# Schedule of the per-head norm multiplies (q and k tiles) inside the short-convolution loop of the projection stage

A Trainium2 kernel in raw Bass, reviewed for correctness before it was run.

## The reference

~~~python
import jax, jax.numpy as jnp
from jax import lax
import numpy as np
D_MODEL = 1024
BATCH = 1
SEQ = 512
DEPTH = 1
SC_WIDTH = 512
SC_GROUPS = 4
SC_KERNEL = 3
DN_HEADS = 8
DN_DK = 64
DN_DV = 64
DN_KEY = DN_HEADS * DN_DK
DN_VAL = DN_HEADS * DN_DV
DN_CONV = 4
DN_CHUNK = 64
PEER_HEADS = 8
PEER_NKEYS = 128
PEER_EXPERTS = PEER_NKEYS * PEER_NKEYS
PEER_QDIM = 256
PEER_HALF = PEER_QDIM // 2
PEER_TOPK = 16
PEER_BLOCK = 128
NORM_EPS = 1e-6
IN_SIZES = (SC_WIDTH, SC_WIDTH, SC_WIDTH, DN_KEY, DN_KEY, DN_VAL, DN_VAL,
            DN_HEADS, DN_HEADS, D_MODEL, D_MODEL)
IN_COLS = 3 * SC_WIDTH + 2 * DN_KEY + 2 * DN_VAL + 2 * DN_HEADS + 2 * D_MODEL
kernel_name = "hybrid_conv_deltanet_peer_block"
def rmsnorm(x, w):
    xf = x.astype(jnp.float32)
    y = xf * lax.rsqrt(jnp.mean(xf * xf, axis=-1, keepdims=True) + NORM_EPS)
    return (y * w.astype(jnp.float32)).astype(x.dtype)
def l2norm(x):
    return x * lax.rsqrt(jnp.sum(x * x, axis=-1, keepdims=True) + NORM_EPS)
def split_cols(t, sizes):
    outs, start = [], 0
    for s in sizes:
        outs.append(t[..., start:start + s])
        start += s
    return outs
def causal_dwconv(x, w):
    K = w.shape[0]
    T = x.shape[1]
    xp = jnp.pad(x, ((0, 0), (K - 1, 0), (0, 0)))
    acc = xp[:, 0:T] * w[0]
    for k in range(1, K):
        acc = acc + xp[:, k:k + T] * w[k]
    return acc
def gated_delta_rule(q, k, v, g, beta):
    B, T, H, dk = q.shape
    dv = v.shape[-1]
    C = DN_CHUNK
    n = T // C
    def to_chunks(t):
        return jnp.moveaxis(t.reshape((B, n, C) + t.shape[2:]), 3, 1)
    qc, kc, vc, gc, bc = (to_chunks(t) for t in (q, k, v, g, beta))
    G = jnp.cumsum(gc, axis=-1)
    incl = jnp.tril(jnp.ones((C, C), dtype=bool))
    strict = jnp.tril(jnp.ones((C, C), dtype=bool), -1)
    diff = G[..., :, None] - G[..., None, :]
    decay = jnp.where(incl, jnp.exp(jnp.where(incl, diff, 0.0)), 0.0)
    kb = kc * bc[..., None]
    vb = vc * bc[..., None]
    L = jnp.einsum('bhnid,bhnjd->bhnij', kb, kc) * jnp.where(strict, decay, 0.0)
    eye = jnp.eye(C, dtype=L.dtype)
    rhs = jnp.concatenate([vb, kb * jnp.exp(G)[..., None]], axis=-1)
    sol = lax.linalg.triangular_solve(eye + L, rhs, left_side=True, lower=True,
                                      unit_diagonal=True)
    u, w = sol[..., :dv], sol[..., dv:]
    a_qk = jnp.einsum('bhnid,bhnjd->bhnij', qc, kc) * decay
    qg = qc * jnp.exp(G)[..., None]
    kdec = kc * jnp.exp(G[..., -1:] - G)[..., None]
    glast = jnp.exp(G[..., -1])
    xs = tuple(jnp.moveaxis(t, 2, 0) for t in (u, w, qg, a_qk, kdec, glast))
    def step(S, inp):
        u_n, w_n, qg_n, a_n, kd_n, gl_n = inp
        v_new = u_n - jnp.einsum('bhck,bhkv->bhcv', w_n, S)
        o = jnp.einsum('bhck,bhkv->bhcv', qg_n, S) + jnp.einsum('bhij,bhjv->bhiv', a_n, v_new)
        S = S * gl_n[..., None, None] + jnp.einsum('bhck,bhcv->bhkv', kd_n, v_new)
        return S, o
    S0 = jnp.zeros((B, H, dk, dv), dtype=q.dtype)
    _, o = lax.scan(step, S0, xs)
    return o.transpose(1, 0, 3, 2, 4).reshape(B, T, H, dv)
def token_mixer(h, w_in, sc_conv_w, dn_conv_w, dn_a_log, dn_dt_bias, dn_out_norm,
                w_sc_out, w_dn_out, w_mix_out):
    B, T, _ = h.shape
    proj = h @ w_in
    (sc_b, sc_c, sc_x, dn_q, dn_k, dn_v, dn_z, dn_a, dn_b,
     gate_sc, gate_dn) = split_cols(proj, IN_SIZES)
    br_sc = (sc_b * causal_dwconv(sc_c * sc_x, sc_conv_w)) @ w_sc_out
    qkv = jax.nn.silu(causal_dwconv(jnp.concatenate([dn_q, dn_k, dn_v], axis=-1), dn_conv_w))
    q, k, v = split_cols(qkv.astype(jnp.float32), (DN_KEY, DN_KEY, DN_VAL))
    q = l2norm(q.reshape(B, T, DN_HEADS, DN_DK)) * (DN_DK ** -0.5)
    k = l2norm(k.reshape(B, T, DN_HEADS, DN_DK))
    v = v.reshape(B, T, DN_HEADS, DN_DV)
    beta = jax.nn.sigmoid(dn_b.astype(jnp.float32))
    g = -jnp.exp(dn_a_log.astype(jnp.float32)) * jax.nn.softplus(
        dn_a.astype(jnp.float32) + dn_dt_bias.astype(jnp.float32))
    o = gated_delta_rule(q, k, v, g, beta)
    z = dn_z.astype(jnp.float32).reshape(B, T, DN_HEADS, DN_DV)
    o = (rmsnorm(o, dn_out_norm) * jax.nn.silu(z)).astype(h.dtype).reshape(B, T, DN_VAL)
    br_dn = o @ w_dn_out
    merged = jax.nn.sigmoid(gate_sc) * br_sc + jax.nn.sigmoid(gate_dn) * br_dn
    return merged @ w_mix_out
def peer(h, w_q, sub_keys, u_tab, v_tab):
    B, T, D = h.shape
    K = PEER_TOPK
    q = (h @ w_q).reshape(B, T, PEER_HEADS, 2, PEER_HALF)
    s = jnp.einsum('bthpd,hpnd->bthpn', q, sub_keys).astype(jnp.float32)
    v1, i1 = lax.top_k(s[..., 0, :], K)
    v2, i2 = lax.top_k(s[..., 1, :], K)
    cand = (v1[..., :, None] + v2[..., None, :]).reshape(B, T, PEER_HEADS, K * K)
    cidx = (i1[..., :, None] * PEER_NKEYS + i2[..., None, :]).reshape(B, T, PEER_HEADS, K * K)
    top_s, pos = lax.top_k(cand, K)
    eidx = jnp.take_along_axis(cidx, pos, axis=-1)
    gates = jax.nn.softmax(top_s, axis=-1)
    E = PEER_HEADS * K
    eidx = eidx.reshape(B, T, E)
    gates = gates.reshape(B, T, E).astype(h.dtype)
    nb = T // PEER_BLOCK
    def blk(t):
        return jnp.moveaxis(t.reshape((B, nb, PEER_BLOCK) + t.shape[2:]), 1, 0)
    def expert_block(args):
        hb, ib, gb = args
        u = jnp.take(u_tab, ib, axis=0)
        act = jax.nn.gelu(jnp.einsum('btd,bted->bte', hb, u), approximate=False)
        vv = jnp.take(v_tab, ib, axis=0)
        return jnp.einsum('bte,bted->btd', gb * act, vv)
    out = lax.map(expert_block, (blk(h), blk(eidx), blk(gates)))
    return jnp.moveaxis(out, 0, 1).reshape(B, T, D)
def setup_inputs(seed: int = 0) -> dict:
    key = jax.random.key(seed)
    ks = jax.random.split(key, 24)
    D = D_MODEL
    nrm = jax.random.normal
    f32 = jnp.float32
    dt = jnp.exp(jax.random.uniform(ks[9], (DEPTH, DN_HEADS), f32,
                                    np.log(1e-3).astype(np.float32), np.log(1e-1).astype(np.float32)))
    return {
        "x": nrm(ks[0], (BATCH, SEQ, D), f32),
        "c": nrm(ks[1], (BATCH, D), f32),
        "w_ada": nrm(ks[2], (DEPTH, D, 6 * D), f32) * (0.5 * D ** -0.5),
        "b_ada": nrm(ks[3], (DEPTH, 6 * D), f32) * 0.01,
        "norm_pre_mix": 1.0 + 0.05 * nrm(ks[4], (DEPTH, D), f32),
        "norm_post_mix": 1.0 + 0.05 * nrm(ks[5], (DEPTH, D), f32),
        "w_in_mix": nrm(ks[6], (DEPTH, D, IN_COLS), f32) * D ** -0.5,
        "sc_conv_w": nrm(ks[7], (DEPTH, SC_KERNEL, SC_WIDTH), f32) * SC_KERNEL ** -0.5,
        "dn_conv_w": nrm(ks[8], (DEPTH, DN_CONV, 2 * DN_KEY + DN_VAL), f32) * DN_CONV ** -0.5,
        "dn_a_log": jnp.log(jax.random.uniform(ks[10], (DEPTH, DN_HEADS), f32, 1.0, 16.0)),
        "dn_dt_bias": dt + jnp.log(-jnp.expm1(-dt)),
        "dn_out_norm": 1.0 + 0.05 * nrm(ks[11], (DEPTH, DN_DV), f32),
        "w_sc_out": nrm(ks[12], (DEPTH, SC_WIDTH, D), f32) * SC_WIDTH ** -0.5,
        "w_dn_out": nrm(ks[13], (DEPTH, DN_VAL, D), f32) * DN_VAL ** -0.5,
        "w_mix_out": nrm(ks[14], (DEPTH, D, D), f32) * D ** -0.5,
        "norm_pre_ffn": 1.0 + 0.05 * nrm(ks[15], (DEPTH, D), f32),
        "norm_post_ffn": 1.0 + 0.05 * nrm(ks[16], (DEPTH, D), f32),
        "peer_w_q": nrm(ks[17], (DEPTH, D, PEER_HEADS * PEER_QDIM), f32) * D ** -0.5,
        "peer_sub_keys": nrm(ks[18], (DEPTH, PEER_HEADS, 2, PEER_NKEYS, PEER_HALF), f32) * PEER_HALF ** -0.5,
        "peer_u": nrm(ks[19], (PEER_EXPERTS, D), f32) * D ** -0.5,
        "peer_v": nrm(ks[20], (PEER_EXPERTS, D), f32) * (PEER_HEADS * PEER_TOPK) ** -0.5,
    }
def reference(x, c, w_ada, b_ada, norm_pre_mix, norm_post_mix, w_in_mix, sc_conv_w,
              dn_conv_w, dn_a_log, dn_dt_bias, dn_out_norm, w_sc_out, w_dn_out, w_mix_out,
              norm_pre_ffn, norm_post_ffn, peer_w_q, peer_sub_keys, peer_u, peer_v):
    for l in range(DEPTH):
        mod = jax.nn.silu(c) @ w_ada[l] + b_ada[l]
        sh1, sc1, gt1, sh2, sc2, gt2 = jnp.split(mod[:, None, :], 6, axis=-1)
        h = rmsnorm(x, norm_pre_mix[l]) * (1.0 + sc1) + sh1
        y = token_mixer(h, w_in_mix[l], sc_conv_w[l], dn_conv_w[l], dn_a_log[l],
                        dn_dt_bias[l], dn_out_norm[l], w_sc_out[l], w_dn_out[l], w_mix_out[l])
        x = x + gt1 * rmsnorm(y, norm_post_mix[l])
        h = rmsnorm(x, norm_pre_ffn[l]) * (1.0 + sc2) + sh2
        y = peer(h, peer_w_q[l], peer_sub_keys[l], peer_u, peer_v)
        x = x + gt2 * rmsnorm(y, norm_post_ffn[l])
    return x
_drawn_inputs = setup_inputs
def setup_inputs(seed=0):
    import zlib
    import numpy as np
    out = dict(_drawn_inputs(seed))
    spreads = {}
    factors = {'norm_post_ffn': 4.041}
    for name, (base, spread) in spreads.items():
        noise = np.random.default_rng([zlib.crc32(name.encode()), seed]).standard_normal(out[name].shape)
        drawn = base * np.exp(spread * noise) if base else spread * noise
        out[name] = __import__('jax').numpy.asarray(drawn.astype(out[name].dtype))
    for name, factor in factors.items():
        out[name] = (out[name] * factor).astype(out[name].dtype)
    return out
~~~

## The kernel before

This version deadlocked:

~~~text
DeadlockException: Deadlock detected!
simulate(): machine quiescent with 18 timeline(s) still parked — deadlock:
  core 0 I-1104: parked on SemWait { wait: SyncWait { sync_type: semaphore, id: 114, ant_name: Some("w_hi_ready"), wait_mode: sem_ge_imm, wait_value: Some(26), wait_reg: None }, receive_overhead_ns: 35 }
  core 0 I-1106: parked on DeviceAcquire { device: Engine { engine: Pool, component: WAIT_STAGE }, role: OTHER, parts: DeviceParts { mask: 65535, mode: 0 } }
  core 0 I-1108: parked on DeviceAcquire { device: Engine { engine: Pool, component: WAIT_STAGE }, role: OTHER, parts: DeviceParts { mask: 65535, mode: 0 } }
  core 0 I-1336: parked on SemWait { wait: SyncWait { sync_type: semaphore, id: 119, ant_name: Some("tile_done"), wait_mode: sem_ge_imm, wait_value: Some(24), wait_reg: None }, receive_overhead_ns: 4 }
  core 0 I-1693: parked on SemWait { wait: SyncWait { sync_type: semaphore, id: 120, ant_name: Some("raw_ready"), wait_mode: sem_ge_imm, wait_value: Some(24), wait_reg: None }, receive_overhead_ns: 7 }
  core 0 I-1695: parked on DeviceAcquire { device: Engine { engine: DVE, component: WAIT_STAGE }, role: OTHER, parts: DeviceParts { mask: 65535, mode: 0 } }
  core 0 I-1697: parked on DeviceAcquire { device: Engine { engine: DVE, component: WAIT_STAGE }, role: OTHER, parts: DeviceParts { mask: 65535, mode: 0 } }
  core 0 I-1699: parked on DeviceAcquire { device: Engine { engine: DVE, component: WAIT_STAGE }, role: OTHER, parts: DeviceParts { mask: 65535, mode: 0 } }
[cut]
~~~

Parts that the change does not touch are left out, as marked.

~~~python
from contextlib import ExitStack
import numpy as np
import concourse.bass as bass
from concourse import mybir
F32 = mybir.dt.float32
F32R = mybir.dt.float32r
U32 = mybir.dt.uint32
ALU = mybir.AluOpType
ACT = mybir.ActivationFunctionType
AX = mybir.AxisListType
P = 128
T = 512
D = 1024
TT = T // P
KT = D // P
H, DK = 8, 64
HJ = H // 2
CH = 64
EPS = 1e-6
MOD = 6 * KT
SH1, SC1, GT1, SH2, SC2, GT2 = (KT * n for n in range(6))
N_SC, N_QKV, N_Z = 12, 12, 4
N_PROJ = N_SC + N_QKV + N_Z
NEG = -1e30
PH, TOPK, NKEYS = 8, 16, 128
AB = 32 + H
TB = 32
ND = 3
TD = ND * P
EXP_TILES = NKEYS
NS = PH * TOPK
R = 4
G = 4
U_HEAD, U_MID, U_TAIL, U_UNITS = 8, 2, 2, (0, 1, 2, 4, 5, 6)
U_ITER = len(U_UNITS)
NR = TD // (2 * TB)
N_RETR = U_MID + PH * U_HEAD + U_TAIL
N_EARLY = N_RETR + NR * U_ITER
DOT_HEAD, DOT_ITER = 8, 8
U_DONE = PH * DOT_HEAD + NR * DOT_ITER
OWN_GELU = 8
# ... lines 42 to 90 left out
def program(nc, a, out, spill, acts):
    widths = constants()[0]
    starts = {n: sum(list(widths.values())[:i]) for i, n in enumerate(widths)}
    with ExitStack() as top:
        def sb(ctx, name, shape, dt=F32):
            return ctx.enter_context(nc.sbuf_tensor(name, shape, dt))
        def sem(ctx, name):
            return ctx.enter_context(nc.semaphore(name))
        bank = [top.enter_context(nc.psum_tensor(f"bank{i}", [P, 512], F32)) for i in range(8)]
        cst = sb(top, "cst", [P, sum(widths.values())])
        C = {n: cst[:, at:at + widths[n]] for n, at in starts.items()}
# ... lines 102 to 113 left out
        with ExitStack() as mix:
            env["zT"] = sb(mix, "zT", [P, HJ, T])
            env["scT"] = sb(mix, "scT", [P, HJ, T])
            with ExitStack() as delta:
                env["qkvT"] = sb(delta, "qkvT", [P, 12, T])
                env["small"] = small = sb(delta, "small", [H, 8 * P + T])
                env["sel_head"] = small[:, 0:4 * P].rearrange("h (n m) -> h n m", n=H)
# ... lines 121 to 156 left out
def project_stage(nc, a, env):
    g = env
    bank, C, mod, norms, stat, eps = g["bank"], g["C"], g["mod"], g["norms"], g["stat"], g["eps"]
    x_tok, h_hi, h_lo, qkvT, zT, scT = (g[n] for n in ("x_tok", "h_hi", "h_lo", "qkvT", "zT", "scT"))
    rows, cols, e_kd, e_g, be_g, neg_sel = (g[n] for n in ("decay_rows", "decay_cols", "e_kd", "e_g", "be_g", "neg_sel"))
    sel_head, carry = g["sel_head"], g["carry"]
    sb, sem = g["sb"], g["sem"]
    AR = 4
    NA, NA1 = MOD, SC1 + KT
    WR = 4
    Q0, S0, Z0 = 0, N_QKV, N_QKV + N_SC
    with ExitStack() as ctx:
# ... lines 169 to 194 left out
        (ada_used, hi_ready, lo_ready, ab_hi, ab_lo, ab_done, tile_done, raw_ready, raw_used, conv_done, silu_done, sq_done, ss_done, norm_done,
         inv_done, spread_done, unit_done, conv_chain, cols_turned, exped, last_v) = (sem(ctx, n) for n in (
             "ada_used", "w_hi_ready", "w_lo_ready", "ab_hi_ready", "ab_lo_ready", "ab_done", "tile_done", "raw_ready", "raw_used", "conv_done",
             "silu_done", "square_done", "square_sum_done", "norm_done", "norm_inverted", "norm_spread", "unit_done", "conv_chain",
             "cols_turned", "gates_exped", "p_last"))
        V = Steps(sem(ctx, "p_vector"), ["pads", "eps"]
                  + ["rstd"] + [f"xn{t}" for t in range(TT)] + ["mod1", "scale_p", "scale1"] + [f"lo{k}" for k in range(KT)]
                  + ["a_bias", "a_max", "a_neg", "a_min", "b_plus", "beta", "softplus", "g", "G", "G_left", "cols", "pads_u", "be_g"])
        A = Steps(sem(ctx, "p_scalar"), ["c_silu"] + [f"sq{t}" for t in range(TT)] + ["std"] + [x for k in range(KT) for x in (f"h{k}", f"hi{k}")])
        E = Steps(sem(ctx, "p_tensor"), [f"xT{k}" for k in range(KT)])
        xT_ps = bank
        ab_ps, proj_ps, ss_ps, spread_ps = bank[0], bank[1:5], bank[5], bank[6:8]
        with nc.Block() as block:
            @block.sync
# ... lines 209 to 235 left out
            def _(pe):
# ... lines 237 to 249 left out
                for n in range(N_PROJ):
# ... lines 251 to 268 left out
                    if 16 <= n < 24:
                        m = n - 16
                        if m == 0:
                            pe.wait_ge(inv_done, 1)
                        if m >= 2:
                            pe.wait_ge(unit_done, m - 1)
                        nc.tensor.matmul(spread_ps[m % 2][:], sel16[:, m * P:(m + 1) * P], nrm[:], start=True, stop=True).then_inc(spread_done, 1)
            @block.gpsimd
            def _(pool):
                pool.wait_ge(ab_hi, 1)
                nc.gpsimd.tensor_tensor(wab_lo, w_ab[:], wab_hi.bitcast(F32), ALU.subtract).then_inc(ab_lo, 1)
                for n in range(N_PROJ):
                    pool.wait_ge(hi_ready, n + 1)
                    nc.gpsimd.tensor_tensor(w_lo[:, n % 2], wring[:, n % WR], w_hi[:, n % 2].bitcast(F32), ALU.subtract).then_inc(lo_ready, 1)
            @block.scalar
            def _(act):
                act.wait_ge(s_c, 16)
                nc.scalar.activation(c_row[:], c_row[:], ACT.Silu).then_inc(*A.step("c_silu"))
                act.wait_ge(s_x, 16 * TT)
                for t in range(TT):
                    nc.scalar.activation(xn[:, t * D:(t + 1) * D], x_tok[:, t, :], ACT.Square, accum_out=stat[:, 0, t:t + 1]).then_inc(*A.step(f"sq{t}"))
                act.wait_ge(*A.after(f"sq{TT - 1}"))
                act.wait_ge(*V.after("eps"))
                nc.scalar.activation(stat[:, 1, :], stat[:, 0, :], ACT.Sqrt, bias=eps[:], scale=1.0 / D).then_inc(*A.step("std"))
                def split(n):
                    act.wait_ge(s_w[n % WR], 16 * (n // WR) + 16)
                    nc.scalar.activation(w_hi[:, n % 2], wring[:, n % WR], ACT.Copy).then_inc(hi_ready, 1)
                act.wait_ge(s_wab, 16)
                nc.scalar.activation(wab_hi, w_ab[:], ACT.Copy).then_inc(ab_hi, 1)
                for n in range(2):
                    split(n)
                act.wait_ge(*V.after("scale1"))
                for k in range(KT):
                    act.wait_ge(*E.after(f"xT{k}"))
                    if k >= 2:
                        act.wait_ge(*V.after(f"lo{k - 2}"))
                    nc.scalar.activation(h_raw[:, k % 2], xT_ps[k][:], ACT.Identity, bias=mod[:, SH1 + k:SH1 + k + 1],
                                         scale=scale1[:, k:k + 1]).then_inc(*A.step(f"h{k}"))
                    act.wait_ge(*A.after(f"h{k}"))
                    nc.scalar.activation(h_hi[:, k, :], h_raw[:, k % 2], ACT.Copy).then_inc(*A.step(f"hi{k}"))
                def silu(n):
                    act.wait_ge(conv_done, n + 1)
                    nc.scalar.activation(qkvT[:, n, :], acc[:, n % 2, :], ACT.Silu).then_inc(silu_done, 1)
                    if n < 8:
                        act.wait_ge(silu_done, n + 1)
                        if n >= 2:
                            act.wait_ge(ss_done, n - 1)
                        nc.scalar.activation(sq[:, n % 2, :], qkvT[:, n, :], ACT.Square).then_inc(sq_done, 1)
                act.wait_ge(ab_done, 1)
                nc.scalar.activation(rows[:, 1, :], ab_ps[32:32 + H, :], ACT.Exp, scale=-1.0).then_inc(exped, 1)
                nc.scalar.activation(exp_a[:], g["a_log"][:], ACT.Exp).then_inc(exped, 1)
                act.wait_ge(*V.after("a_min"))
                nc.scalar.activation(ga[:, 2, :], ga[:, 2, :], ACT.Exp).then_inc(exped, 1)
                act.wait_ge(exped, 3)
                nc.scalar.activation(ga[:, 2, :], ga[:, 2, :], ACT.Ln, bias=1.0).then_inc(exped, 1)
                for n in range(N_PROJ):
                    act.wait_ge(tile_done, n + 1)
                    if n < Z0:
                        if n >= WR:
                            act.wait_ge(raw_used, n - WR + 1)
                        nc.scalar.activation(raw[:, n % WR, 3:3 + T], proj_ps[n % WR][:], ACT.Copy).then_inc(raw_ready, 1)
                    else:
                        nc.scalar.activation(zT[:, n - Z0, :], proj_ps[n % WR][:], ACT.Silu).then_inc(raw_ready, 1)
                    if n + 2 < N_PROJ:
                        split(n + 2)
                    if 1 <= n <= N_QKV:
                        silu(n - 1)
                    if n == N_QKV:
                        act.wait_ge(ss_done, 8)
                        nc.scalar.activation(nrm[:], ss_ps[0:2 * H, :], ACT.Sqrt, bias=eps[0:2 * H]).then_inc(norm_done, 1)
                        act.wait_ge(*V.after("cols"))
                        nc.scalar.activation(e_kd[:], cols[:, 2], ACT.Exp).then_inc(exped, 1)
                        nc.scalar.activation(e_g[:], cols[:, 0], ACT.Exp).then_inc(exped, 1)
            @block.vector
            def _(dve):
                nc.vector.memset(raw[:, :, 0:3], 0.0).then_inc(*V.step("pads"))
                nc.vector.memset(eps[:], EPS).then_inc(*V.step("eps"))
                def mod_column(n):
                    dve.wait_ge(s_ada[n % AR], 16 * (n // AR + 1))
                    nc.vector.scalar_tensor_tensor(ada[:, n % AR], ada[:, n % AR], 1.0, c_row[:], ALU.mult, ALU.mult,
                                                   accum_out=mod[:, n:n + 1]).then_inc(ada_used, 1)
                dve.wait_ge(*A.after("c_silu"))
                for n in range(AR):
                    mod_column(n)
                dve.wait_ge(*A.after("std"))
                nc.vector.reciprocal(stat[:, 2, :], stat[:, 1, :]).then_inc(*V.step("rstd"))
                dve.wait_ge(*V.after("rstd"))
                for t in range(TT):
                    nc.vector.tensor_scalar(xn[:, t * D:(t + 1) * D], x_tok[:, t, :], stat[:, 2, t:t + 1], None, ALU.mult).then_inc(*V.step(f"xn{t}"))
                for n in range(AR, NA1):
                    mod_column(n)
                dve.wait_ge(ada_used, NA1)
                dve.wait_ge(s_small, 16 * 9)
                nc.vector.tensor_tensor(mod[:, SH1:SC1 + KT], mod[:, SH1:SC1 + KT], b_ada[:, SH1:SC1 + KT], ALU.add).then_inc(*V.step("mod1"))
                dve.wait_ge(*V.after("mod1"))
                nc.vector.tensor_scalar(scale1[:], mod[:, SC1:SC1 + KT], 1.0, None, ALU.add).then_inc(*V.step("scale_p"))
                dve.wait_ge(*V.after("scale_p"))
                nc.vector.tensor_tensor(scale1[:], scale1[:], norms[:, 0, :], ALU.mult).then_inc(*V.step("scale1"))
                for k in range(KT):
                    dve.wait_ge(*A.after(f"hi{k}"))
                    nc.vector.tensor_tensor(h_lo[:, k, :], h_raw[:, k % 2], h_hi[:, k, :].bitcast(F32), ALU.subtract).then_inc(*V.step(f"lo{k}"))
                nc.vector.tensor_scalar(neg_sel[:], sel_head[:, :, 0:1].rearrange("h n o -> h (n o)"), -1.0, None, ALU.mult)
                dve.wait_ge(*E.after(f"xT{KT - 1}"))
                dve.wait_ge(ab_done, 1)
                nc.vector.tensor_scalar(ga[:, 0, :], ab_ps[0:H, :], g["dt_bias"][:], None, ALU.add).then_inc(*V.step("a_bias"))
                dve.wait_ge(*V.after("a_bias"))
                nc.vector.tensor_scalar(ga[:, 1, :], ga[:, 0, :], 0.0, None, ALU.max).then_inc(*V.step("a_max"))
                nc.vector.tensor_scalar(ga[:, 2, :], ga[:, 0, :], -1.0, None, ALU.mult).then_inc(*V.step("a_neg"))
                dve.wait_ge(*V.after("a_neg"))
                nc.vector.tensor_tensor(ga[:, 2, :], ga[:, 0, :], ga[:, 2, :], ALU.min).then_inc(*V.step("a_min"))
                n_chain = 0
                def convolve(n):
                    c0 = 3 * n
                    dve.wait_ge(raw_ready, n + 1)
                    nc.vector.tensor_scalar(conv[:, 0, :], raw[:, n % WR, 3:3 + T], dn_w[:, n, 3:4], None, ALU.mult).then_inc(conv_chain, 1)
                    for k in (2, 1):
                        dve.wait_ge(conv_chain, c0 + 3 - k)
                        nc.vector.scalar_tensor_tensor(conv[:, 3 - k, :], raw[:, n % WR, k:k + T], dn_w[:, n, k:k + 1], conv[:, 2 - k, :],
                                                       ALU.mult, ALU.add).then_inc(conv_chain, 1)
                    dve.wait_ge(conv_chain, c0 + 3)
                    if n >= 2:
                        dve.wait_ge(silu_done, n - 1)
                    nc.vector.scalar_tensor_tensor(acc[:, n % 2, :], raw[:, n % WR, 0:T], dn_w[:, n, 0:1], conv[:, 2, :],
                                                   ALU.mult, ALU.add).then_inc(conv_done, 1)
                    dve.wait_ge(conv_done, n + 1)
                    dve.sem_inc(raw_used, 1)
                for n in range(N_QKV):
                    for m in range(2):
                        mod_column(NA1 + 2 * n + m)
                    convolve(n)
                    if n == 0:
                        dve.wait_ge(exped, 4)
                        nc.vector.tensor_scalar(rows[:, 1, :], rows[:, 1, :], 1.0, None, ALU.add).then_inc(*V.step("b_plus"))
                        dve.wait_ge(*V.after("b_plus"))
                        nc.vector.reciprocal(rows[:, 1, :], rows[:, 1, :]).then_inc(*V.step("beta"))
                    if n == 1:
                        nc.vector.tensor_tensor(ga[:, 0, :], ga[:, 1, :], ga[:, 2, :], ALU.add).then_inc(*V.step("softplus"))
                        dve.wait_ge(*V.after("softplus"))
                        nc.vector.tensor_scalar(ga[:, 1, :], ga[:, 0, :], exp_a[:], -1.0, ALU.mult, ALU.mult).then_inc(*V.step("g"))
                        dve.wait_ge(*V.after("g"))
                        nc.vector.tensor_tensor_scan(rows[:, 0, :], carry, ga[:, 1, :], 0.0, ALU.mult, ALU.add).then_inc(*V.step("G"))
                        dve.wait_ge(*V.after("G"))
                        by_chunk = rows[:, 0, :].rearrange("h (n c) -> h n c", c=CH)
                        nc.vector.tensor_tensor(rows[:, 2, :].rearrange("h (n c) -> h n c", c=CH), by_chunk[:, :, CH - 1:CH].to_broadcast([H, T // CH, CH]),
                                                by_chunk, ALU.subtract).then_inc(*V.step("G_left"))
                    if n == 8:
                        dve.wait_ge(cols_turned, 1)
                        nc.vector.tensor_copy(cols[:].rearrange("p a t h -> p (a t h)"), bank[0][:, 0:3 * TT * H]).then_inc(*V.step("cols"))
                n_chain = 3 * N_QKV
                dve.wait_ge(*V.after("G_left"))
                nc.vector.memset(upad[:, 0:2], 0.0).then_inc(*V.step("pads_u"))
                units = 0
                for j in range(N_SC // 3):
                    c, x, b = (S0 + 3 * j + m for m in range(3))
                    for m in range(2):
                        mod_column(NA1 + 2 * N_QKV + 2 * j + m)
                    dve.wait_ge(raw_ready, x + 1)
                    nc.vector.tensor_tensor(upad[:, 2:2 + T], raw[:, c % WR, 3:3 + T], raw[:, x % WR, 3:3 + T], ALU.mult).then_inc(raw_used, 2)
                    dve.wait_ge(raw_used, x + 1)
                    if j == 0:
                        dve.wait_ge(*V.after("pads_u"))
                    nc.vector.tensor_scalar(conv[:, 0, :], upad[:, 2:2 + T], sc_w[:, j, 2:3], None, ALU.mult).then_inc(conv_chain, 1)
                    for k in (1, 0):
                        n_chain += 1
                        dve.wait_ge(conv_chain, n_chain)
                        nc.vector.scalar_tensor_tensor(conv[:, 2 - k, :], upad[:, k:k + T], sc_w[:, j, k:k + 1], conv[:, 1 - k, :],
                                                       ALU.mult, ALU.add).then_inc(conv_chain, 1)
                    n_chain += 1
                    dve.wait_ge(conv_chain, n_chain)
                    if j == 0:
                        dve.wait_ge(norm_done, 1)
                        nc.vector.reciprocal(nrm[:], nrm[:]).then_inc(inv_done, 1)
                    dve.wait_ge(raw_ready, b + 1)
                    nc.vector.tensor_tensor(scT[:, j, :], conv[:, 2, :], raw[:, b % WR, 3:3 + T], ALU.mult).then_inc(raw_used, 1)
                    if j == 0:
                        dve.wait_ge(exped, 6)
                        nc.vector.tensor_tensor(be_g[:], e_g[:], cols[:, 1], ALU.mult).then_inc(*V.step("be_g"))
                    for m in range(units, (0, 2, 4, 8)[j]):
                        dve.wait_ge(spread_done, m + 1)
                        nc.vector.tensor_tensor(qkvT[:, m, :], qkvT[:, m, :], spread_ps[m % 2][:], ALU.mult).then_inc(unit_done, 1)
                    units = (0, 2, 4, 8)[j]
                dve.wait_ge(ada_used, NA)
                nc.vector.tensor_tensor(mod[:, GT1:MOD], mod[:, GT1:MOD], b_ada[:, GT1:MOD], ALU.add).then_inc(last_v, 1)
def delta_stage(nc, a, env):
    g_ = env
    bank, C, eps = g_["bank"], g_["C"], g_["eps"]
    qkvT, zT = g_["qkvT"], g_["zT"]
    rows, cols, e_kd, e_g, be_g, neg_sel = (g_[n] for n in ("decay_rows", "decay_cols", "e_kd", "e_g", "be_g", "neg_sel"))
    sel_head, sel_pair, carry = g_["sel_head"], g_["sel_pair"], g_["carry"]
    sb, sem = g_["sb"], g_["sem"]
    G2 = range(2)
    with ExitStack() as ctx:
        g_row = sb(ctx, "decay_row", [H, P])
        g_heads = sb(ctx, "decay_by_head", [H, H, P])
        dec = sb(ctx, "decay", [P, 2, HJ, CH])
        decT = sb(ctx, "decayT", [P, 2, HJ, CH])
        kbT = sb(ctx, "kbT", [P, HJ, P])
        qgT = sb(ctx, "qgT", [P, HJ, P])
        egT = sb(ctx, "egT", [P, HJ, P])
        kdec = sb(ctx, "kdec", [P, H, DK])
        rw = sb(ctx, "rhs_w", [P, H, DK])
        rv = sb(ctx, "rhs_v", [P, H, DK])
        L, LT = (sb(ctx, n, [P, HJ, CH]) for n in ("L", "LT"))
        aT = sb(ctx, "attnT", [P, 2, HJ, CH])
        W = {(n, g): sb(ctx, f"{n}_{g}", [P, HJ, CH]) for g in G2
             for n in ("A", "AT", "CT", "B", "BT", "PT", "QT")}
        u = sb(ctx, "u", [P, 2, HJ, DK])
        wT = sb(ctx, "wT", [P, HJ, P])
        qkv = sb(ctx, "qkv_tile", [P, 12, P])
        S = sb(ctx, "state", [P, HJ, DK])
        Sd = sb(ctx, "state_decayed", [P, HJ, DK])
        vn = sb(ctx, "v_new", [P, 2, HJ, DK])
        oS = sb(ctx, "o_state", [P, 2, HJ, DK])
        o = sb(ctx, "o", [P, 2, HJ, DK])
        on = sb(ctx, "o_normed", [P, HJ, 2, DK])
        ost = sb(ctx, "o_stat", [P, 3, H])
        pre_v = ["S0"]
        loop_v = ["pre0", "preT0", "pre1", "preT1", "kb", "kdec", "rw", "rv", "qg"]
        for g in G2:
            loop_v += [f"L{g}", f"LT{g}", f"aT{g}"]
        levels_v = ["P1", "P2", "P3", "P4", "MT", "Q1", "TT"]
        loop_v += [f"{x}{g}" for x in levels_v for g in G2] + ["u0", "u1"]
        for c in G2:
            loop_v += [f"Sd{c}", f"vn{c}0", f"vn{c}1", f"S{c}", f"o{c}"]
        loop_v += ["osq", "oss", "ostd", "on", "oT"]
        loop_a = ["egT"] + [f"{x}{g}" for g in G2 for x in ("dec", "decT")]
        loop_a += [f"{x}{g}" for x in ["A2", "A2T", "A4", "A4T", "A8", "P", "M", "M2"] for g in G2] + ["wT0", "wT1"]
        loop_a += ["oi00", "oi01", "oi10", "oi11", "ostd"]
        loop_p = ["tile"] + [f"{x}{g}" for g in G2 for x in ("near", "nearT", "farT")] + ["row"]
        loop_e = ["grow0", "grow1", "betaT", "GT", "kX", "vX"] + [f"{x}{g}" for g in G2 for x in ("kk", "kkT", "qk")]
        loop_e += [f"{x}{g}" for x in ["A2", "A2T", "A4", "A4T", "PA2", "A8", "PA4", "PA8", "P", "M", "MT", "M2", "Q1", "TT"] for g in G2]
        loop_e += ["u0", "u1", "wT"]
        for c in G2:
            loop_e += [f"wS{c}0", f"wS{c}1", f"oi{c}0", f"oi{c}1", f"dS{c}", f"oa{c}"]
        loop_e += ["oT"]
        sv, sa, se, spl = (sem(ctx, f"dn_{n}") for n in ("vector", "scalar", "tensor", "pool"))
        V0 = Steps(sv, pre_v)
        V, A, E = Steps(sv, loop_v, len(pre_v)), Steps(sa, loop_a), Steps(se, loop_e)
        Q0, Q = Steps(spl, ["row"]), Steps(spl, loop_p, 1)
        held = sem(ctx, "held")
        def flat(t):
            return t.rearrange("p j m -> p (j m)")
        def mask(name):
            return C[name].unsqueeze(1).to_broadcast([P, HJ, CH])
        def b4(n):
            return bank[n][:].rearrange("p (j m) -> p j m", j=HJ)
        def c4(n):
            return bank[n][:, 0:HJ * CH].rearrange("p (j m) -> p j m", j=HJ)
        RC = tuple(slice(CH * c, CH * c + CH) for c in range(2))
        with nc.Block() as block:
            @block.scalar
            def _(act):
                with act.Fori(0, TT) as tt:
                    act.wait_ge(*E.after("GT", tt))
                    nc.scalar.activation(flat(egT[:]), bank[3][:], ACT.Exp).then_inc(*A.step("egT"))
                    for g in G2:
                        for d, v, name in ((dec, "pre", "dec"), (decT, "preT", "decT")):
                            act.wait_ge(*V.after(f"{v}{g}", tt))
                            nc.scalar.activation(flat(d[:, g]), flat(d[:, g]), ACT.Exp).then_inc(*A.step(f"{name}{g}"))
                    def take(name, dst, src, g):
                        act.wait_ge(*E.after(f"{name}{g}", tt))
                        nc.scalar.activation(flat(dst[:]), bank[src][:, 0:HJ * CH], ACT.Copy).then_inc(*A.step(f"{name}{g}"))
                    b0 = (4, 7)
                    b1 = (5, 0)
                    for name, dst, bs in (("A2", "B", b0), ("A2T", "BT", b1), ("A4", "A", b0), ("A4T", "AT", b1), ("A8", "B", b0),
                                          ("P", "BT", b0), ("M", "A", b1), ("M2", "B", b0)):
                        for g in G2:
                            if name == "A4T":
                                act.wait_ge(*V.after(f"P1{g}", tt))
                            take(name, W[dst, g], bs[g], g)
                    act.wait_ge(*E.after("wT", tt))
                    for c in G2:
                        nc.scalar.activation(wT[:, :, RC[c]], c4((2, 1)[c]), ACT.Copy).then_inc(*A.step(f"wT{c}"))
                    for c in G2:
                        r = slice(CH * c, CH * c + CH)
                        for g in G2:
                            act.wait_ge(*E.after(f"oi{c}{g}", tt))
                            nc.scalar.activation(oS[r, g], bank[5 + g][r, 0:HJ * DK], ACT.Copy).then_inc(*A.step(f"oi{c}{g}"))
                    act.wait_ge(*V.after("oss", tt))
                    nc.scalar.activation(ost[:, 1, :], ost[:, 0, :], ACT.Sqrt, bias=eps[:], scale=1.0 / DK).then_inc(*A.step("ostd"))
            @block.gpsimd
            def _(pool):
                def by_head(at):
                    nc.gpsimd.tensor_copy(g_row[:], rows[:, 0, at])
                    return nc.gpsimd.tensor_tensor(g_heads[:], rows[:, 0, at].unsqueeze(1).to_broadcast([H, H, P]),
                                                   neg_sel[:].unsqueeze(2).to_broadcast([H, H, P]), ALU.mult)
                by_head(slice(0, P)).then_inc(*Q0.step("row"))
                with pool.Fori(0, TT) as tt:
                    pool.wait_ge(*V.after("oT", tt, 1))
                    nc.gpsimd.tensor_copy(qkv[:], qkvT[:, :, bass.ds(tt * P, P)]).then_inc(*Q.step("tile"))
                    for g in G2:
                        pool.wait_ge(*V.after(f"L{g}", tt))
                        nc.gpsimd.tensor_tensor(W["A", g][:], L[:], mask("neg_near"), ALU.mult).then_inc(*Q.step(f"near{g}"))
                        pool.wait_ge(*V.after(f"LT{g}", tt))
                        nc.gpsimd.tensor_tensor(W["AT", g][:], LT[:], mask("neg_nearT"), ALU.mult).then_inc(*Q.step(f"nearT{g}"))
                        nc.gpsimd.tensor_tensor(W["CT", g][:], LT[:], mask("neg_farT"), ALU.mult).then_inc(*Q.step(f"farT{g}"))
                    by_head(bass.ds((tt * P + P) % T, P)).then_inc(*Q.step("row"))
            @block.tensor
            def _(pe):
                with pe.Fori(0, TT) as tt:
                    tok = bass.ds(tt * P, P)
                    pe.wait_ge(*V.after("oT", tt, 1))
                    def group(name, n, products, transpose=False):
                        for j in range(HJ):
                            lhs, rhs = products(j)
                            if transpose:
                                last = nc.tensor.transpose(bank[n][:, j * P:(j + 1) * P], lhs, C["ident"])
                            else:
                                last = nc.tensor.matmul(bank[n][:, j * P:(j + 1) * P], lhs, rhs, start=True, stop=True)
                        last.then_inc(*E.step(name))
                    def by_chunk(name, n, products):
                        for j in range(HJ):
                            for r in RC:
                                lhs, rhs = products(j, r)
                                dst = bank[n][r, j * CH:(j + 1) * CH]
                                last = nc.tensor.matmul(dst, lhs, rhs, start=True, stop=True)
                        last.then_inc(*E.step(name))
                    pe.wait_ge(*Q.after("row", tt, 1))
                    for g in G2:
                        for c, r in enumerate(RC):
                            nc.tensor.matmul(c4(g)[r], C["ones"][0:H, 0:CH], g_heads[:, g * HJ:g * HJ + HJ, r], start=True, stop=False)
                            last = nc.tensor.matmul(c4(g)[r], g_row[:, r], sel_head[:, g * HJ:g * HJ + HJ, :], start=False, stop=True)
                        last.then_inc(*E.step(f"grow{g}"))
                    group("betaT", 2, lambda j: (sel_pair[:, j, :], rows[:, 1, tok]))
                    group("GT", 3, lambda j: (sel_pair[:, j, :], rows[:, 0, tok]))
                    pe.wait_ge(*Q.after("tile", tt))
                    group("kX", 4, lambda j: (qkv[:, HJ + j, :], None), transpose=True)
                    group("vX", 5, lambda j: (qkv[:, 2 * HJ + j, :], None), transpose=True)
                    pe.wait_ge(*V.after("kb", tt))
                    pe.sem_inc(held, 1)
                    for g, banks in ((0, (6, 7, 0)), (1, (1, 2, 3))):
# ... lines 600 to 613 left out
                    VA, AA, PA = (lambda n: V.after(n, tt)), (lambda n: A.after(n, tt)), (lambda n: Q.after(n, tt))
# ... lines 615 to 674 left out
            def _(dve):
                nc.vector.memset(S[:], 0.0).then_inc(*V0.step("S0"))
                with dve.Fori(0, TT) as tt:
                    tok = bass.ds(tt * P, P)
                    VA, AA, EA, PA = ((lambda n, s=s: s.after(n, tt)) for s in (V, A, E, Q))
# ... lines 680 to 762 left out
def merge_stage(nc, a, env):
# ... lines 764 to 768 left out
    NM, NW = 3 * KT, 4 * KT
    with ExitStack() as ctx:
# ... lines 771 to 796 left out
        V = Steps(sv, loop_v, len(pre_v) + len(loop_v))
        V2, A2 = Steps(sv, post_v, len(pre_v) + (1 + n_loop) * len(loop_v)), Steps(sa, post_a, 4)
        E2 = Steps(se, [f"y{half}_{t}" for t in range(TT) for half in range(2)], 4)
        PARTS = ((0, 0), (0, 1), (1, 0))
# ... lines 801 to 947 left out
def retrieve_stage(nc, a, env, acts):
# ... lines 949 to 955 left out
    KC = TOPK + 7 * 8 + 8
    NQ = 2 * PH
    B0 = NQ + U_MID
    T0 = B0 + PH * U_HEAD
    NPIECE = T0 + U_TAIL
    with ExitStack() as ctx:
# ... lines 962 to 1002 left out
        OWN, DENSE = (ND,), tuple(range(ND))
        V0 = Steps(sv, pre_v)
        VA = Steps(sv, steps(OWN), len(pre_v))
        VO = Steps(sv, own_v, VA.base + PH * len(VA.names))
        VB = Steps(sv, steps(DENSE), VO.base + len(own_v))
        VP = Steps(sv, post_v, VB.base + PH * len(VB.names))
# ... lines 1009 to 1301 left out
def scatter_stage(nc, a, env, spill, acts):
# ... lines 1303 to 1308 left out
    UT = 8
    UB, SLOTS = TB // UT, 2
    NU = UB * SLOTS
    RH = 4
    with ExitStack() as ctx:
# ... lines 1314 to 1322 left out
        hi_ready, lo_ready, piece_done, gelu_done = (sem(ctx, f"sc_{n}") for n in ("hi_ready", "lo_ready", "piece_done", "gelu_done"))
        units = [f"unit{u}" for u in range(NU)]
        sv, se, sa = (sem(ctx, n) for n in ("hot_ready", "dense", "copied_blocks"))
        stored = [sem(ctx, f"stored{i}") for i in range(SLOTS)]
        V, E, A = Steps(sv, units), Steps(se, units, NU), Steps(sa, units, NU)
        tile_of = {u: m for m, u in enumerate(U_UNITS)}
        with nc.Block() as block:
            @block.vector
            def _(dve):
                with dve.Fori(0, NR) as i:
                    for u in range(NU):
                        dve.wait_ge(*(E.after(f"unit{u - RH}", i) if u >= RH else E.after(f"unit{NU + u - RH}", i, 1)))
                        nc.vector.tensor_tensor(hot1[:, u % RH], C["iota"].unsqueeze(1).to_broadcast([P, UT, P]),
                                                idxT[:, 0, bass.ds(i * (NU * UT) + u * UT, UT)].unsqueeze(2).to_broadcast([P, UT, P]), ALU.is_equal)
                        for t in range(UT):
                            at = bass.ds(i * (NU * UT) + (u * UT + t), 1)
                            last = nc.vector.tensor_scalar(hot2[:, u % RH, t, :], C["iota"], idxT[:, 1, at], gateT[:, at], ALU.is_equal, ALU.mult)
                        last.then_inc(*V.step(f"unit{u}"))
                        if u in tile_of:
                            m = tile_of[u]
# ... lines 1343 to 1359 left out
            def _(pe):
                with pe.Fori(0, NR) as i:
                    for u in range(NU):
                        pe.wait_ge(*(A.after(f"unit{u - 2}", i) if u >= 2 else A.after(f"unit{NU + u - 2}", i, 1)))
                        pe.wait_ge(*V.after(f"unit{u}", i))
                        for t in range(UT):
                            last = nc.tensor.matmul(bank[2 * (u % 2) + t // 4][:, t % 4 * P:(t % 4 + 1) * P], hot1[:, u % RH, t, :], hot2[:, u % RH, t, :],
                                                    start=True, stop=True)
                        last.then_inc(*E.step(f"unit{u}"))
                        if u in tile_of:
                            m = tile_of[u]
# ... lines 1371 to 1378 left out
            def _(act):
# ... lines 1380 to 1382 left out
                def body(i, more):
                    for u in range(NU):
                        slot = u // UB
                        if u % UB == 0:
                            act.wait_ge(stored[slot], i * 16 + 16)
                        act.wait_ge(*E.after(f"unit{u}", i))
                        for b in range(2):
                            t = u % UB * UT + 4 * b
                            last = nc.scalar.activation(block_g[:, slot, :, t:t + 4], bank[2 * (u % 2) + b][:].rearrange("p (t n) -> p n t", t=4), ACT.Copy)
                        last.then_inc(*A.step(f"unit{u}"))
                        if u in tile_of:
                            m = tile_of[u]
# ... lines 1395 to 1409 left out
            def _(sp):
                def body(i, more):
                    for u in range(NU):
# ... lines 1413 to 1417 left out
                        if u % UB == UB - 1:
                            slot = u // UB
                            sp.wait_ge(*A.after(f"unit{u}", i))
                            sp.dma_start(spill[:, :, bass.ds(i * SLOTS + slot, 1)].rearrange("p g o j t -> p (g o) j t"), block_g[:, slot].rearrange("p (g j) t -> p g j t", j=4)).then_inc(stored[slot], 16)
                for m in range(2):
# ... lines 1423 to 1432 left out
def expert_stage(nc, a, env, spill, acts, out):
# ... lines 1434 to 1439 left out
    NE, NX = N_EARLY, EXP_TILES
    GX = NX // G
    NL = NX - NE
    GL = NL // G
# ... lines 1444 to 1677 left out
SPILL = (P, EXP_TILES // 4, TD // TB, 4, TB)
ACTS = (N_EARLY, P, TD)
def kernel(**inputs):
# ... lines 1681 to 1684 left out
    aps = {n: nc.dram_tensor(f"in_{n}_dram", v.shape, mybir.dt.from_np(v.dtype), kind="ExternalInput").ap() for n, v in laid.items()}
    out = nc.dram_tensor("out_dram", (T, D), F32, kind="ExternalOutput").ap()
    spill = nc.dram_tensor("gate_scratch", SPILL, F32, kind="Internal").ap()
    acts = nc.dram_tensor("gelu_scratch", ACTS, F32, kind="Internal").ap()
# ... lines 1689 to 1692 left out
~~~

## The change

The Vector engine scales the eight q and k tiles in `qkvT` by inverse norms that the Tensor engine spreads across partitions into two alternating PSUM banks. These multiplies are interleaved with the four short-convolution steps so that the spreads hide behind the projection matmuls. The change puts the multiply into a helper `unit(m)` and runs none, then tiles 0–1, then 2–5, then 6–7 in the four steps. The spread for tile `m` can then always find its bank freed by the multiply of tile `m - 2` while the projections go on.

~~~diff
--- before.py
+++ after.py
@@ -416,9 +416,11 @@
                         nc.vector.tensor_copy(cols[:].rearrange("p a t h -> p (a t h)"), bank[0][:, 0:3 * TT * H]).then_inc(*V.step("cols"))
                 n_chain = 3 * N_QKV
                 dve.wait_ge(*V.after("G_left"))
                 nc.vector.memset(upad[:, 0:2], 0.0).then_inc(*V.step("pads_u"))
-                units = 0
+                def unit(m):
+                    dve.wait_ge(spread_done, m + 1)
+                    nc.vector.tensor_tensor(qkvT[:, m, :], qkvT[:, m, :], spread_ps[m % 2][:], ALU.mult).then_inc(unit_done, 1)
                 for j in range(N_SC // 3):
                     c, x, b = (S0 + 3 * j + m for m in range(3))
                     for m in range(2):
                         mod_column(NA1 + 2 * N_QKV + 2 * j + m)
@@ -442,12 +444,10 @@
                     nc.vector.tensor_tensor(scT[:, j, :], conv[:, 2, :], raw[:, b % WR, 3:3 + T], ALU.mult).then_inc(raw_used, 1)
                     if j == 0:
                         dve.wait_ge(exped, 6)
                         nc.vector.tensor_tensor(be_g[:], e_g[:], cols[:, 1], ALU.mult).then_inc(*V.step("be_g"))
-                    for m in range(units, (0, 2, 4, 8)[j]):
-                        dve.wait_ge(spread_done, m + 1)
-                        nc.vector.tensor_tensor(qkvT[:, m, :], qkvT[:, m, :], spread_ps[m % 2][:], ALU.mult).then_inc(unit_done, 1)
-                    units = (0, 2, 4, 8)[j]
+                    for m in ((), (0, 1), (2, 3, 4, 5), (6, 7))[j]:
+                        unit(m)
                 dve.wait_ge(ada_used, NA)
                 nc.vector.tensor_tensor(mod[:, GT1:MOD], mod[:, GT1:MOD], b_ada[:, GT1:MOD], ALU.add).then_inc(last_v, 1)
 def delta_stage(nc, a, env):
     g_ = env
~~~

## The check

The check is the build for the chip, then a run in the instruction-level simulator with its race detector on. The run must end, and the outputs must be finite and agree with the reference within bounds. The ways it can end:

A. it passes
B. a data race: two accesses to the same memory (SBUF, PSUM or DRAM) that nothing orders, a PSUM bank conflict among them
C. a semaphore race: a wait that different increments can meet, or an increment or clear that is not ordered with a wait and can change what the wait sees
D. deadlock or hang: instructions wait on each other for ever, whether the build finds the cycle, the simulator stops, or the run times out
E. NaN or inf turns up in an output or on the way
F. wrong values: finite, but they differ from the reference by more than the check allows
G. a read of memory that was never written or still holds another tile's data, or an access out of bounds
H. the build refuses the kernel: no space, an operand or instruction that the hardware rules do not allow, or a check of the builder such as low-precision accumulation
I. the chip stops the program with an error

## The review, before the run

**Why the old order stopped.** With `S0 = 12`, step j=3 has c=21, x=22, b=23. DVE was parked on `raw_ready >= 24`, which is `dve.wait_ge(raw_ready, b + 1)` at j=3. ACT was parked on `tile_done >= 24`, so PE had finished tile 22 but not tile 23. At n=22, m=6, PE runs `pe.wait_ge(unit_done, m - 1)`, which is 5. Unit 4 came only after the wait for raw tile 23, which closed the cycle.

**New order, traced.**
- j=1 (c=15, x=16, b=17) runs units 0 and 1. They need spreads from n=16 and n=17. The first needs `inv_done`, set at j=0; the second has no unit wait.
- j=2 (c=18, x=19, b=20) runs units 2–5.
  - Unit 2 needs the n=18 spread, which waits `unit_done >= 1`.
  - Unit 3 needs n=19, which waits for 2.
  - Unit 4 needs n=20, which waits for 3, given by unit 2.
  - Unit 5 needs n=21, which waits for 4, given by unit 3.
- n=22 waits for 5 and n=23 waits for 6. Both are now met inside j=2.
- j=3 then gets raw tiles 22 and 23 and runs units 6 and 7.

**Can PE reach n=21 while DVE is held at unit 5?** This is the new wait, so it is the doubtful place.
- `hi_ready >= 22` comes from `split(21)`, called by ACT at n=19.
- ACT at n=19, 20 and 21 needs `raw_used` 16, 17 and 18. That count is 18 after j=1.
- ACT at n=22 and n=23 needs 19 and 20. The `then_inc(raw_used, 2)` at the start of j=2 gives 20 before any unit.
- Projection bank n%4 at n=21 should need only the evacuation of tile 17, although those PE lines are hidden.
- `lo_ready` follows `hi_ready` on Pool with no DVE wait.

**Ada ring against the weight stream.** DVE uses columns 16–39 in the convolutions and 40–47 in the j loop, two per step. With `AR = 4`, loading column 47 needs 44 columns used, which is true early in j=1. The sync queue therefore should not need j=3 to start before it loads weight 21. Its code is hidden, but the ring size bounds the wait.

**Counts.**
- The tuples cover 0..7 once and in order: 8 spreads, 8 `unit_done`.
- `raw_used` is 12 + 3 per step, and `x + 1 = 14 + 3j` matches the wait.
- `conv_chain` is 36 + 3 per step and is untouched.
- `hi_ready` reaches 28 (2 + 26), matching Pool's 28 trips.

**PSUM banks 6 and 7.** PE writes `spread_ps[m % 2]` only after unit m−2 has finished reading. DVE reads only after `spread_done >= m + 1`. Unit 5 reads bank 7 while n=22 may write bank 6, whose reader, unit 4, is done. No collision.

**`qkvT[:, m, :]` in place.** The earlier accesses are ACT's Silu and Square. They precede `norm_done`, on which DVE waits at j=0. No projection-stage reader appears after the multiply. The operation has one PSUM input and one SBUF input, which the Trainium skill's PSUM page allows for VectorE.

**Rings.** `upad` is rewritten at j+1 only after the `conv_chain` wait, and `conv` only after that and the `raw_used >= x + 1` wait, which also covers the previous `scT` read. The raw slots are guarded by `raw_used`.

**Tail.** Tiles 24–27 go to `zT` and need no `raw_used`; their projection banks wait for ACT only. DVE ends with `ada_used >= NA` (48 = 16 + 24 + 8).

**Numerics.** The arithmetic per tile is unchanged; only the time of execution moves. `units` has no other use in this DVE block, and `unit` captures only names in scope.

**Least trust.** Everything after PE's n=22 was not reached by the failing run: the last projection tiles and all later stages. A leftover mistake there, such as in the column order of the host weights or the handover of `qkvT` and `zT` to the delta stage, would show only now. Nothing visible points to one.

Chances: A 75%, B 6%, C 3%, D 5%, E 1%, F 7%, G 1%, H 1%, I 1%.

Forecast: A.

## The result

The version passed the check. It also gave the right result on a Trainium2 chip.

## Why

The change decides the result. Both versions run the same eight multiplies in the same order and differ only in which step of the `j` loop holds each. The earlier run deadlocked; this one ended with matching outputs.

**The old cycle.** With `S0 = Q0 + N_QKV = 12`, step j=3 has x=22 and b=23. In DVE's old code, `dve.wait_ge(raw_ready, b + 1)`, a wait for 24, stands before that step's multiplies, which were units 4 to 7. In PE's code the spread stands after the lines marked as left out in each trip, and trip n=22 (m=6) runs `pe.wait_ge(unit_done, m - 1)`, a wait for 5. The fifth increment of `unit_done` is unit 4.
- DVE waited for raw tile 23 before unit 4.
- ACT waited on `tile_done` 24 before copying raw tile 23.
- PE could not enter trip 23 before unit 4.

The tool shows the waits on `raw_ready` 24 and `tile_done` 24. Its `w_hi_ready` 26 agrees: ACT's last finished split was `split(24)`, called at n=22. PE's own wait is not in the printed part of the list, so that link comes from the code.

**The new order.** Units 2 to 5 now follow step j=2, before any wait of j=3. PE's waits for 5 at n=22 and 6 at n=23 are therefore met without raw tile 22 or 23. Of the spreads, step j=3 needs only 6 and 7, issued at those trips.

**The new waits at j=2.** Unit 5 needs the spread of trip n=21.
- The high half of weight tile 21 comes from `split(n + 2)` at ACT's n=19, and ACT passes its own wait at n=21 once `raw_used` is 18.
- The count is 12 from the convolutions and 3 from each of j=0 and j=1, which makes 18.
- The first increment of j=2 makes it 20, enough for ACT's raw copies at n=22 and n=23.

PE's spread 5 waits for `unit_done` 4, and units 0 to 3 precede unit 5 in DVE order.

**PSUM banks 6 and 7.** Spread m overwrites `spread_ps[m % 2]` only after unit m−2. Unit m reads only after `spread_done` reaches m+1. Four multiplies in a row do not loosen either rule.

**Slips (not run).**
- With the order of the units kept, leaving unit 4 (and so unit 5) in j=3 would restore the cycle. Unit 4 is the move that matters: the old stop at `tile_done` 24 shows that tile 22 was posted although its spread was blocked. By that order tile 23 would also be posted before trip 23's wait, so unit 5 could probably have stayed in j=3.
- Moving too far forward fails as well. Unit 5 in j=0 would need `split(21)`, while ACT at n=19 waits for `raw_used` 16, and j=0 ends at 15.
- Changing `m - 1` to `m - 2` in PE's wait could hide the cycle, but would let a spread overwrite a bank whose multiply had not run.

**In-place `qkvT`.** ACT's Square of these tiles precedes `norm_done`, and the norms are inverted in j=0, before unit 0.

**Not settled.** PE's and sync's full loops are not printed, so the bank and ring waits there rest on the pass. One passing run does not show how much slack the new order has, or whether it is faster.

## On a chip

A simulator pass leaves open whether the ordering still holds at the chip's real timing; the Trainium skill's PSUM page says that two engines in one bank and quadrant at once raise an error on the chip and can give wrong data. In the code, the `spread_done` and `unit_done` waits keep PE's spreads and DVE's multiplies apart in the spread banks whatever the speed. The chip result reported here was right, but how many runs it covers is not shown.

## The review in hindsight

The forecast was right. The deciding step was "Unit 4 came only after the wait for raw tile 23, which closed the cycle", followed by the trace of PE's trips 22 and 23 against the new order. The review then tested the later of the two waits that the change moved into j=2, unit 5 at n=21, with `raw_used` counted to 18 and 20. That was the right worry, since moving consumers earlier can close a new cycle.

One weak place: "No projection-stage reader appears after the multiply" holds only for the printed code, and the review did not mark that limit there as it did for the projection banks. It also did not separate the move that was needed, unit 4, from unit 5, which the printed waits suggest could have stayed in j=3.

## What to carry to other kernels

When a deadlock is fixed by moving consumers of a double-buffered bank earlier, write for each trip of the producer the count it waits for and the step that supplies that count. Then do the reverse for every moved consumer: follow its producer back through each engine and check that none of them needs something this engine does only later. Moving work earlier can close a cycle just as moving it later can, so count both directions. Use the wait values in a deadlock report to place each engine that it shows parked; an engine not shown has to be placed from the code.
